# Two-layer modulated network with differential attention, spatial gating and convolution branches

A Trainium2 kernel in raw Bass, and a series of changes to it. Each change is traced through the code, then its result is given.

Each of two layers projects its normalised rows through eight of its ten weight groups, runs four attention heads, and adds the gated output projection to `X`. Sync loads each group into `wraw`; the scalar engine rounds it into `W[:, 0]` (`w_hi`), the vector engine stores the remainder in `W[:, 1]` (`w_lo`), and the tensor engine accumulates three products per block. In the head loop the tensor engine writes scores to PSUM banks 0 to 5 and passes transposes, value products and norm sums through banks 6 and 7 as numbered slots, which `slot_full`, `slot_hi` and `slot_free` hand on. Gpsimd forms the swapped rotary products and combines the upper half of each tile's probabilities, and sync moves `bz_d` and `yT_d` tiles. Everything is ordered by counting semaphores, some kept per layer (`own`) and some running through both layers (`shared`).

## The inputs

The reference program's inputs, by name, type and shape:

~~~text
x: float32 [1, 1024, 1024]
c: float32 [1, 1024]
ctx: float32 [1, 256, 1024]
c_ctx: float32 [1024]
w_mod: float32 [2, 1024, 3072]
b_mod: float32 [2, 3072]
norm_g: float32 [2, 1024]
w_in: float32 [2, 1024, 3840]
w_out: float32 [2, 1024, 1024]
sgu_norm_g: float32 [2, 256]
sgu_w: float32 [2, 4, 128, 128]
sgu_b: float32 [2, 4, 128]
lambda_q1: float32 [2, 64]
lambda_k1: float32 [2, 64]
lambda_q2: float32 [2, 64]
lambda_k2: float32 [2, 64]
subln_g: float32 [2, 128]
conv_w: float32 [2, 3, 256]
conv_b: float32 [2, 256]
final_g: float32 [1024]
~~~

## The kernel

This version passes the check below. Parts that the changes do not touch are left out, as marked.

~~~python
import math
from contextlib import ExitStack
import numpy as np
import concourse.bass as bass
from concourse import mybir
F32 = mybir.dt.float32
F32R = mybir.dt.float32r
ACT = mybir.ActivationFunctionType
ALU = mybir.AluOpType
AX = mybir.AxisListType
P = 128
D = 1024
KT = D // P
DEPTH = 2
CTX_TILES = 2
LAT_TILES = 8
TILES = CTX_TILES + LAT_TILES
ROWS = TILES * P
D_IN = 3840
GRID_W = 64
HEADS = 4
HD = 64
EPS = 1e-6
GW = 512
COL_U, COL_AZ, COL_Q, COL_K, COL_V, COL_BZ, COL_CB, COL_CX = 0, 512, 768, 1280, 1792, 2304, 2816, 3328
GROUPS = [(COL_U, 512), (COL_AZ, 256), (COL_CB, 512), (COL_CX, 512), (COL_BZ, 512),
          (COL_Q, 512), (COL_K, 512), (COL_V, 512), (0, 512), (512, 512)]
G_UV, G_AZ, G_CBC, G_CXZ, G_BZ, G_Q, G_K, G_V, G_O0, G_O1 = range(10)
NG = len(GROUPS)
NORM_CHUNKS = [(0, 2), (2, 6), (6, 10)]
SC = 1.0 / math.sqrt(HD)
V_BSH, V_BSC, V_G, V_SUB, V_CW, V_CB, V_SB, V_ROWS = 0, 8, 16, 24, 25, 31, 33, 37
def q_tiles(l):
    return list(range(TILES)) if l < DEPTH - 1 else list(range(CTX_TILES, TILES))
def row_chunks(l):
    c = [(0, 256, 0, 256), (256, 512, 1, 0), (768, 512, 2, 0)]
    return c if l < DEPTH - 1 else c[1:]
def lam_init(l):
    return 0.8 - 0.6 * math.exp(-0.3 * l)
def q_turns(l):
    return [(0, 4), (4, 8), (8, 10)] if l < DEPTH - 1 else [(2, 6), (6, 10)]
K_TURNS = [(0, 4), (4, 8), (8, 10)]
def key_turns(t):
    return [(0, 2)] if t < CTX_TILES else K_TURNS
def chunk_of(t):
    return (0, 2) if t < 2 else ((2, 6) if t < 6 else (6, 10))
def head_steps(l):
    steps, ts, rms = [], q_tiles(l), None
    for n, t in enumerate(ts):
        steps.append(("scores", t))
        if rms:
            steps.append(("rms", rms))
            rms = None
        if n:
            steps.append(("turn", ts[n - 1]))
            if chunk_of(ts[n - 1])[1] == t:
                rms = chunk_of(ts[n - 1])
                steps.append(("values", rms))
    steps += [("turn", ts[-1]), ("values", chunk_of(ts[-1])), ("rms", chunk_of(ts[-1]))]
    return steps
def head_slots(l):
    n = 2 * len(q_turns(l)) + 2 * len(K_TURNS)
    for kind, what in head_steps(l):
        n += {"scores": 0, "rms": 1, "values": 1, "turn": len(key_turns(what)) if kind == "turn" else 0}[kind]
    assert n % 2 == 0
    return n
def build(nc, x, c, ctx_in, c_ctx, w_mod, b_mod, norm_g, w_in, w_out, sgu_g, sgu_w, sgu_b,
          lq1, lk1, lq2, lk2, subln_g, conv_w, conv_b, final_g, cos_t, sin_t, out,
          x1_d, yT_d, bz_d, gate_d):
    with ExitStack() as st:
        def sb(name, shape, dt=F32):
            return st.enter_context(nc.sbuf_tensor(name, shape, dt))
        def sem(name):
            return st.enter_context(nc.semaphore(name))
        H = sb("H", [P, 2 * KT * ROWS], F32R)
        QX = sb("QX", [P, TILES * 3 * GW])
        W = sb("W", [P, 2, KT, GW], F32R)
        RAW = sb("RAW", [P, 4 * ROWS])
        SM = sb("SM", [P, 2048])
# ... lines 80 to 92 left out
        Z = sb("Z", [P, 2, 2])
        rz = sb("rz", [P, 4, 2])
        ez = sb("ez", [P, TILES])
        PS = st.enter_context(nc.psum_tensor("PS", [P, 8, 512], F32))
        PF = PS[:, :, :].rearrange("p b n -> p (b n)")
        Hs = H[:, :].rearrange("p (s k n) -> p s k n", s=2, k=KT)
        X = QX[:, 0:TILES * D].rearrange("p (r d) -> p r d", d=D)
        XT = TILES * D
# ... lines 101 to 121 left out
        mod_turned, mod_cols, gate_sums = sem("mod_turned"), sem("mod_cols"), sem("gate_sums")
        gate_rows, gate_out, bgate_in = sem("gate_rows"), sem("gate_out"), sem("bgate_in")
        w_raw, w_hi, w_lo, w_used = sem("w_raw"), sem("w_hi"), sem("w_lo"), sem("w_used")
        shared = [
            "n_sq", "n_ms", "n_root", "n_rstd", "n_xn", "n_turned", "n_hi", "n_h", "sg_ms",
            "sg_root", "sg_rstd", "sg_in", "sgw_turned", "sgw_ready", "sg_full", "sg_free",
            "ya_ready", "cc_cx", "yc_ready", "yc_out", "bz_ready", "bz_out", "rope_mul",
            "rope_swap", "rope_ready", "ctx_qk", "v_hi", "v_lo", "gate_in", "y_hi", "y_lo", "n_lo"]
        own = [
            "p_full", "p_free", "sg_sq", "sg_v", "ya_turned", "ya_cols", "conv", "slot_full",
            "slot_hi", "slot_free", "max0", "max1", "s_full0", "s_full1", "exp0", "exp1", "rz_done",
            "coef", "comb", "comb_mul", "comb_low", "q_hi", "ln_done", "yb_ready", "y_out", "bzh_in", "o_full", "o_z",
            "o_x"]
        once = [
            "f_sq", "f_ms", "f_root", "f_rstd", "f_y", "f_out", "fg_in", "x_out"]
        common = {n: sem(n) for n in shared + once}
        common["x_in"] = [sem(f"x_in{i}") for i in range(3)]
        common["y_in"] = [sem(f"y_in{i}") for i in range(4)]
        S = [{**common, **{n: sem(f"L{l}_{n}") for n in own}} for l in range(DEPTH)]
        def unit_base(l):
            nq = len(q_tiles(l))
            base, n = [], 0
            for units in (nq, nq, 4, 4, 4, nq, TILES, TILES):
                base.append(n)
                n += units
            return base + [n]
        def group_end(l, g):
            if g >= G_O0:
                return S[l]["o_full"], len(q_tiles(l)) * (g - G_O0 + 1)
            return S[l]["p_full"], unit_base(l)[g + 1]
        block = st.enter_context(nc.Block())
        @block.sync
        def _(sp):
# ... lines 155 to 167 left out
            def load_gate_bias(l):
                sp.dma_start(RAW[:, 3 * D:4 * D], b_mod[l, 2 * D:3 * D].partition_broadcast(P)).then_inc(bgate_in, 16)
            def store_gates(l):
                for j in range(2):
                    sp.wait_ge(gate_rows, 4 * l + 2 * j + 2)
                    sp.dma_start(gate_d[l, j], RAW[:, 4 * D:5 * D]).then_inc(gate_out, 16)
# ... lines 174 to 186 left out
            store_gates(1)
            def load_group(l, g):
                n = NG * l + g
                if n:
                    sp.wait_ge(w_lo, KT * n)
                else:
                    sp.wait_ge(gate_out, 16 * 2 * DEPTH)
                col, w = GROUPS[g]
                src = (w_out if g >= G_O0 else w_in)[l, :, col:col + w]
                sp.dma_start(wraw[:, :, 0:w], src.rearrange("(k p) n -> p k n", p=P)).then_inc(w_raw, 16)
            for l in range(DEPTH):
                s = S[l]
                ts = q_tiles(l)
                nq, lo_row = len(ts), ts[0] * P
                if l == 0:
                    load_group(l, G_UV)
                    sp.wait_ge(wm_used, DEPTH * KT)
                    sp.dma_start(X[:, 0:2, :], ctx_in[0].rearrange("(r p) d -> p r d", p=P)).then_inc(s["x_in"][0], 16)
                    xv = x[0].rearrange("(r p) d -> p r d", p=P)
                    sp.dma_start(X[:, 2:6, :], xv[:, 0:4, :]).then_inc(s["x_in"][1], 16)
                    sp.dma_start(X[:, 6:10, :], xv[:, 4:8, :]).then_inc(s["x_in"][2], 16)
                if l:
                    sp.wait_ge(S[l - 1]["sg_v"], len(q_tiles(l - 1)))
                sp.dma_start(sguG[:, :], sgu_g[l].partition_broadcast(P)).then_inc(s["sg_in"], 16)
                load_group(l, G_AZ)
                sp.wait_ge(s["n_lo"], 8 * len(NORM_CHUNKS) + 24 * l)
                sp.dma_start(ws_in, sgu_w[l].rearrange("h p q -> p h q")).then_inc(s["sg_in"], 16)
                load_group(l, G_CBC)
                load_group(l, G_CXZ)
                load_group(l, G_BZ)
                sp.wait_ge(s["ya_cols"], 6 if l == 0 else 4)
                for a in range(2):
                    sp.dma_start(yT_d[a, :, lo_row:ROWS].rearrange("p (r n) -> p r n", n=P),
                                 uv[:, ts[0]:TILES, 256 + P * a:256 + P * (a + 1)]).then_inc(s["y_out"], 16)
                load_group(l, G_Q)
                for i in range(2):
                    sp.wait_ge(s["yc_ready"], i + 1 + 2 * l)
                    sp.dma_start(yT_d[6 + i, :, lo_row:ROWS], SM[:, lo_row:ROWS]).then_inc(s["yc_out"], 16)
                for i in range(4):
                    sp.wait_ge(s["bz_ready"], i + 1 + 4 * l)
                    sp.dma_start(bz_d[i, :, lo_row:ROWS], bzs[:, i, lo_row:ROWS]).then_inc(s["bz_out"], 16)
                load_group(l, G_K)
                load_group(l, G_V)
                load_group(l, G_O0)
                chunks = NORM_CHUNKS if l == 0 else NORM_CHUNKS[1:]
                nch = len(chunks)
                with sp.Fori(0, HEADS) as h:
                    for i, (a, b) in enumerate(chunks):
                        sp.dma_start(SM[:, 1536:1536 + P * (b - a)],
                                     bz_d[bass.ds(h, 1), :, P * a:P * b].rearrange("o p n -> p (o n)")).then_inc(s["bzh_in"], 16)
                        sp.wait_ge(s["yb_ready"], h * nch + (i + 1))
                        sp.dma_start(yT_d[bass.ds(h + 2, 1), :, P * a:P * b].rearrange("o p n -> p (o n)"),
                                     SM[:, 1024:1024 + P * (b - a)]).then_inc(s["y_out"], 16)
                sp.wait_ge(s["y_out"], 16 * HEADS * nch + 32)
                sp.wait_ge(s["yc_out"], 32 + 32 * l)
                sp.wait_ge(s["slot_free"], HEADS * head_slots(l))
                for j in range(2):
                    sp.dma_start(SM[:, D * j:D * (j + 1)], gate_d[l, j]).then_inc(s["gate_in"], 16)
                for i in range(KT):
                    if i >= 4:
                        sp.wait_ge(s["y_lo"], i - 3 + 8 * l)
                    o = XT + ROWS * (i % 4)
                    sp.dma_start(QX[:, o + lo_row:o + ROWS], yT_d[i, :, lo_row:ROWS]).then_inc(s["y_in"][i % 4], 16)
                if l == 0:
                    x0 = S[l]["x_in"][0]
                    sp.dma_start(X[:, 0:2, :], ctx_in[0].rearrange("(r p) d -> p r d", p=P)).then_inc(x0, 16)
                    sp.dma_start(X[:, 2:10, :], x[0].rearrange("(r p) d -> p r d", p=P)).then_inc(x0, 16)
                else:
                    sp.wait_ge(S[0]["x_out"], 16 * TILES)
                    sp.dma_start(X[:, 2:10, :], x1_d[2:10].rearrange("r p d -> p r d")).then_inc(s["x_in"][0], 16)
                load_group(l, G_O1)
                if l == 0:
                    load_group(l + 1, G_UV)
                    for n, r in enumerate(ts):
                        sp.wait_ge(s["o_x"], nq + n + 1)
                        sp.dma_start(x1_d[r], X[:, r, :]).then_inc(s["x_out"], 16)
                else:
                    sp.wait_ge(s["y_lo"], KT + 8 * l)
                    sp.dma_start(QX[:, XT + 1024:XT + 2048], final_g.partition_broadcast(P)).then_inc(s["fg_in"], 16)
                    for n, r in enumerate(ts):
                        sp.wait_ge(s["f_y"], n + 1)
# ... lines 268 to 270 left out
        def _(pool):
            nc.gpsimd.memset(ident[:, :], 0.0).then_inc(ident_ready, 1)
            pool.wait_ge(ident_ready, 1)
            nc.gpsimd.affine_select(out=ident[:, :], in_=ident[:, :], compare_op=ALU.not_equal, fill=1.0,
                                    base=0, pattern=[[-1, P]], channel_multiplier=1).then_inc(ident_ready, 1)
            nc.gpsimd.memset(ones[:, :], 1.0 / P).then_inc(ident_ready, 1)
            pool.wait_ge(tab_in, 32)
            for l in range(DEPTH):
                s = S[l]
                nq, nslot = len(q_tiles(l)), head_slots(l)
                pool.wait_ge(s["p_full"], unit_base(l)[-1])
                pool.wait_ge(s["p_free"], unit_base(l)[-1])
                pool.wait_ge(w_lo, KT * (NG * l + G_O0 + 1))
                with pool.Fori(0, HEADS) as h:
                    for i in range(2):
                        if i:
                            pool.wait_ge(s["rope_ready"], h * 2 + 1 + 8 * l)
                        src = qkv[:, CTX_TILES:TILES, bass.ds(h * P + GW * i, P)].rearrange(
                            "p r (a f e) -> p r a f e", f=2, e=16)
                        dst = swap.rearrange("p r (a f e) -> p r a f e", f=2, e=16)
                        tab = sinT[:, :, :].rearrange("p r (a f e) -> p r a f e", f=2, e=16)
                        for m in range(2):
                            for f in range(2):
                                nc.gpsimd.tensor_tensor(dst[:, :, 2 * m:2 * m + 2, f, :], src[:, :, 2 * m:2 * m + 2, 1 - f, :],
                                                        tab[:, :, :, f, :], ALU.mult).then_inc(s["rope_swap"], 1)
                    for n in range(nq):
                        w = 256 if q_tiles(l)[n] < CTX_TILES else ROWS
                        b = n % 2
                        pool.wait_ge(s["coef"], h * nq + (n + 1))
                        e0, e1 = prob[:, n % 2, 0, w // 2:w], prob[:, n % 2, 1, w // 2:w]
                        nc.gpsimd.tensor_tensor(e1, e1, rz[:, 3, b:b + 1].to_broadcast([P, w - w // 2]), ALU.mult).then_inc(s["comb_mul"], 1)
                        pool.wait_ge(s["comb_mul"], h * nq + (n + 1))
                        nc.gpsimd.tensor_tensor(e0, e0, e1, ALU.add).then_inc(s["comb"], 1)
                    pool.wait_ge(s["slot_free"], h * nslot + nslot)
        @block.tensor
        def _(pe):
            mm = nc.tensor.matmul
            pe.wait_ge(ident_ready, 3)
            pe.wait_ge(vec_in, 16 * 22)
            for l in range(DEPTH):
# ... lines 311 to 335 left out
            def three(o, wt, mv, start, stop):
                mm(o, wt(0), mv(0), start=start, stop=False)
                mm(o, wt(0), mv(1), start=False, stop=False)
                return mm(o, wt(1), mv(0), start=False, stop=stop)
            def rows_unit(bank, r, w, wait_n, last_of_group):
                for k in range(KT):
                    if wait_n is not None:
                        pe.wait_ge(w_lo, wait_n + k + 1)
                    t = three(PS[:, bank, 0:w], lambda i: Hs[:, i, k, P * r:P * (r + 1)],
                              lambda i: W[:, i, k, 0:w], k == 0, k == KT - 1)
                    if last_of_group and k < KT - 1:
                        t.then_inc(w_used, 1)
                return t
            def cols_unit(bank, ct, l, wait_n, last_of_group):
                for k in range(KT):
                    if wait_n is not None:
                        pe.wait_ge(w_lo, wait_n + k + 1)
                    for r0, n, b, o in row_chunks(l):
                        t = three(PS[:, bank + b, o:o + n], lambda i: W[:, i, k, P * ct:P * (ct + 1)],
                                  lambda i: Hs[:, i, k, r0:r0 + n], k == 0, k == KT - 1)
                    if last_of_group and k < KT - 1:
                        t.then_inc(w_used, 1)
                return t
            for l in range(DEPTH):
# ... lines 360 to 431 left out
                with pe.Fori(0, G_O0 - g0) as i:
                    for r in range(TILES):
                        pe.wait_ge(s["p_free"], i * TILES + (ub[g0] + r - 4))
                        t = rows_unit(r % 5, r, GW, None if r else i * KT + KT * (NG * l + g0), r == TILES - 1)
                        t.then_inc(s["p_full"], 1)
                pe.wait_ge(s["p_free"], ub[-1])
                nslot = head_slots(l)
                with pe.Fori(0, HEADS) as h:
                    used = [0]
                    def slot():
                        n = used[0]
                        used[0] += 1
                        if n >= 2:
                            pe.wait_ge(s["slot_free"], h * nslot + (n - 1))
                        return 6 + n % 2
                    for i, turns in enumerate((q_turns(l), K_TURNS)):
                        pe.wait_ge(s["rope_ready"], h * 2 + (i + 1) + 8 * l)
                        pe.wait_ge(s["ctx_qk"], h * 2 + (i + 1) + 8 * l)
                        for m in range(2):
                            for r0, r1 in turns:
                                b = slot()
                                for r in range(r0, r1):
                                    t = nc.tensor.transpose(
                                        PS[:, b, P * (r - r0):P * (r - r0 + 1)],
                                        rope[:, i, r, P * m:P * (m + 1)], ident[:, :])
                                t.then_inc(s["slot_full"], 1)
                    nprep = used[0]
                    pe.wait_ge(s["slot_free"], h * nslot + nprep)
                    pe.wait_ge(s["v_lo"], h + 1 + 4 * l)
                    done = 0
                    for kind, what in head_steps(l):
                        if kind == "scores":
                            for m in range(2):
                                if done:
                                    pe.wait_ge(s[f"exp{m}"], h * nq + done)
                                for r0, n in (((0, 256),) if what < CTX_TILES else ((0, 512), (512, 512), (1024, 256))):
                                    o = 1536 * m + r0
                                    for part in range(2):
                                        t = mm(PF[:, o:o + n], qst[:, m, P * what:P * (what + 1)],
                                               kst[:, part, m, r0:r0 + n], start=(part == 0), stop=(part == 1))
                                t.then_inc(s[f"s_full{m}"], 1)
                            done += 1
                        if kind == "turn":
                            n = what - ts[0]
                            pe.wait_ge(s["comb"], h * nq + (n + 1))
                            pe.wait_ge(s["comb_low"], h * nq + (n + 1))
                            for k0, k1 in key_turns(what):
                                b = slot()
                                for kk in range(k0, k1):
                                    t = nc.tensor.transpose(PS[:, b, P * (kk - k0):P * (kk - k0 + 1)],
                                                            prob[:, n % 2, 0, P * kk:P * (kk + 1)], ident[:, :])
                                t.then_inc(s["slot_full"], 1)
                        if kind == "values":
                            a, e = what
                            w = P * (e - a)
                            nk = CTX_TILES if a < CTX_TILES else TILES
                            b = slot()
                            pe.wait_ge(s["slot_free"], h * nslot + (used[0] - 1))
                            for kk in range(nk):
                                t = three(PS[:, b, 0:w], lambda i: vhl[:, i, kk, :], lambda i: aT[:, i, kk, 0:w],
                                          kk == 0, kk == nk - 1)
                            t.then_inc(s["slot_full"], 1)
                        if kind == "rms":
                            a, e = what
                            w = P * (e - a)
                            b = slot()
                            pe.wait_ge(s["slot_hi"], h * nslot + (used[0] - 1))
                            pe.wait_ge(s["coef"], h * nq + (e - ts[0]))
                            if e < TILES or True:
                                pe.wait_ge(s["q_hi"], h * len(NORM_CHUNKS if l == 0 else NORM_CHUNKS[1:]) + (
                                    [c for c in (NORM_CHUNKS if l == 0 else NORM_CHUNKS[1:])].index(what) + 1))
                            mm(PS[:, b, 0:w], ones[:, :], SM[:, 0:w], start=True, stop=False, skip_group_check=True)
                            for r in range(a, e):
                                t = mm(PS[:, b, P * (r - a):P * (r - a + 1)], ez[:, r:r + 1].to_broadcast([P, P]),
                                       ident[:, :], start=False, stop=(r == e - 1), skip_group_check=True)
                            t.then_inc(s["slot_full"], 1)
                    pe.wait_ge(s["slot_free"], h * nslot + nslot)
                pe.wait_ge(s["slot_free"], HEADS * nslot)
                pe.wait_ge(s["y_lo"], KT + 8 * l)
                for g in range(2):
                    for n, r in enumerate(ts):
                        u = nq * g + n
                        if u >= 5:
                            pe.wait_ge(s["o_z"], u - 4)
                        t = rows_unit(u % 5, r, GW, KT * (NG * l + G_O0 + g) if n == 0 else None, n == nq - 1)
                        t.then_inc(s["o_full"], 1)
        @block.scalar
        def _(act):
            A = nc.scalar.activation
# ... lines 521 to 532 left out
            def split_hi(l, g):
                n = NG * l + g
                w = GROUPS[g][1]
                act.wait_ge(w_raw, 16 * (n + 1))
                for k in range(KT):
                    if n and k < KT - 1:
                        act.wait_ge(w_used, (KT - 1) * (n - 1) + k + 1)
                    elif n:
                        act.wait_ge(*group_end(*divmod(n - 1, NG)))
                    A(W[:, 0, k, 0:w], wraw[:, k, 0:w], ACT.Copy).then_inc(w_hi, 1)
            split_hi(0, G_UV)
            for l in range(DEPTH):
# ... lines 545 to 582 left out
                for g in (G_CBC, G_CXZ, G_BZ):
                    for ct in range(4):
# ... lines 585 to 591 left out
                        elif g == G_CXZ:
                            if ct < 2:
                                act.wait_ge(s["sg_full"], 8 + 8 * l)
                                A(cxz[:, ct, lo:], src, ACT.Copy).then_inc(s["p_free"], 1)
                            else:
                                act.wait_ge(s["cc_cx"], ct - 1 + 2 * l)
                                A(cxz[:, ct - 2, lo:], src, ACT.Silu).then_inc(s["p_free"], 1)
                        else:
                            if ct == 0:
                                act.wait_ge(s["y_out"], 32)
                            A(bzs[:, ct, lo:], src, ACT.Silu).then_inc(s["p_free"], 1)
                            act.wait_ge(s["p_free"], u + 1)
                            A(stat[0:1, 1, 0:1], stat[0:1, 1, 0:1], ACT.Copy).then_inc(s["bz_ready"], 1)
                        if (g, ct) == (G_CBC, 0):
                            act.wait_ge(s["sgw_turned"], 1 + 1 * l)
                            A(wsT[:, :, :], PS[:, 6, :].rearrange("p (h n) -> p h n", h=4), ACT.Copy).then_inc(s["sgw_ready"], 1)
                        if (g, ct) == (G_CXZ, 1):
                            n = 0
                            for a in range(2):
                                for r0, r1 in q_turns(l):
# ... lines 612 to 615 left out
                                    n += 1
                act.wait_ge(s["bz_out"], 64 + 64 * l)
                act.wait_ge(s["yc_out"], 32 + 32 * l)
                if l == DEPTH - 1:
                    for n, r in enumerate(ts):
# ... lines 621 to 625 left out
                with act.Fori(0, G_O0 - g0) as i:
                    for r in range(TILES):
                        if r == TILES - 1:
                            n = NG * l + g0
                            act.wait_ge(w_raw, i * 16 + 16 * (n + 2))
                            for k in range(KT):
                                if k < KT - 1:
                                    act.wait_ge(w_used, i * (KT - 1) + ((KT - 1) * n + k + 1))
                                else:
                                    act.wait_ge(s["p_full"], i * TILES + ub[g0 + 1])
                                A(W[:, 0, k, :], wraw[:, k, :], ACT.Copy).then_inc(w_hi, 1)
                        act.wait_ge(s["p_full"], i * TILES + (ub[g0] + r + 1))
                        A(qkv[:, r, bass.ds(i * GW + GW * (g0 - G_Q), GW)], PS[:, r % 5, :], ACT.Copy).then_inc(s["p_free"], 1)
                nslot = head_slots(l)
                chunks = NORM_CHUNKS if l == 0 else NORM_CHUNKS[1:]
                act.wait_ge(s["p_free"], ub[-1])
                act.wait_ge(w_lo, KT * (NG * l + G_O0 + 1))
                with act.Fori(0, HEADS) as h:
                    for i in range(2):
                        src = qkv[:, 0:CTX_TILES, bass.ds(h * P + GW * (i if l == 0 else 1), P)]
                        for m in range(2):
                            t = A(rope[:, i, 0:CTX_TILES, P * m:P * (m + 1)].rearrange("p r (d n) -> p r d n", d=2),
                                  src[:, :, HD * m:HD * (m + 1)].unsqueeze(2).to_broadcast([P, CTX_TILES, 2, HD]), ACT.Copy)
                        t.then_inc(s["ctx_qk"], 1)
                    A(vhl[:, 0, :, :], qkv[:, :, bass.ds(h * P + 2 * GW, P)], ACT.Copy).then_inc(s["v_hi"], 1)
                    n = 0
                    for i, turns in enumerate((q_turns(l), K_TURNS)):
                        for m in range(2):
                            for r0, r1 in turns:
                                act.wait_ge(s["slot_full"], h * nslot + (n + 1))
                                src = PS[:, 6 + n % 2, 0:P * (r1 - r0)]
                                if i == 0:
# ... lines 658 to 661 left out
                    for kind, what in head_steps(l):
# ... lines 663 to 669 left out
                        if kind == "turn":
                            q = (what - chunk_of(what)[0]) * P
                            for k0, k1 in key_turns(what):
                                act.wait_ge(s["slot_full"], h * nslot + (n + 1))
                                A(aT[:, 0, k0:k1, q:q + P], PS[:, 6 + n % 2, 0:P * (k1 - k0)].rearrange("p (k q) -> p k q", q=P),
                                  ACT.Copy).then_inc(s["slot_hi"], 1)
                                n += 1
                        if kind == "values":
                            w = P * (what[1] - what[0])
                            act.wait_ge(s["slot_full"], h * nslot + (n + 1))
                            A(SM[:, 0:w], PS[:, 6 + n % 2, 0:w], ACT.Square).then_inc(s["slot_hi"], 1)
                            act.wait_ge(s["slot_hi"], h * nslot + (n + 1))
                            A(stat[0:1, 1, 0:1], stat[0:1, 1, 0:1], ACT.Copy).then_inc(s["q_hi"], 1)
                            n += 1
                        if kind == "rms":
                            ch = chunks.index(what)
                            w = P * (what[1] - what[0])
                            act.wait_ge(s["slot_full"], h * nslot + (n + 1))
                            A(SM[:, 512:512 + w], PS[:, 6 + n % 2, 0:w], ACT.Ln).then_inc(s["ln_done"], 1)
                            act.wait_ge(s["ln_done"], h * len(chunks) + (ch + 1))
                            A(SM[:, 512:512 + w], SM[:, 512:512 + w], ACT.Exp, scale=-0.5).then_inc(s["slot_hi"], 1)
                            n += 1
                    act.wait_ge(s["slot_full"], h * nslot + nslot)
                act.wait_ge(s["slot_free"], HEADS * nslot)
                for i in range(KT):
                    act.wait_ge(s["y_in"][i % 4], 16 * (i // 4 + 1) + 32 * l)
                    o = XT + ROWS * (i % 4)
                    A(Hs[:, 0, i, lo:], QX[:, o + lo:o + ROWS], ACT.Copy).then_inc(s["y_hi"], 1)
                split_hi(l, G_O1)
                if l < DEPTH - 1:
                    split_hi(l + 1, G_UV)
                else:
                    for n, r in enumerate(ts):
                        act.wait_ge(s["o_x"], nq + n + 1)
                        if n:
                            act.wait_ge(s["f_sq"], n)
                        A(QX[:, XT + 2048:XT + 3072], X[:, r, :], ACT.Square, accum_out=stat[:, 0, r:r + 1]).then_inc(s["f_sq"], 1)
                        act.wait_ge(s["f_ms"], n + 1)
                        A(stat[:, 1, r:r + 1], stat[:, 1, r:r + 1], ACT.Sqrt).then_inc(s["f_root"], 1)
        @block.vector
        def _(dve):
            V = nc.vector
# ... lines 712 to 746 left out
            def split_lo(l, g):
                n = NG * l + g
                w = GROUPS[g][1]
                for k in range(KT):
                    dve.wait_ge(w_hi, KT * n + k + 1)
                    V.tensor_tensor(W[:, 1, k, 0:w], wraw[:, k, 0:w], W[:, 0, k, 0:w].bitcast(F32), ALU.subtract).then_inc(w_lo, 1)
            split_lo(0, G_UV)
            for l in range(DEPTH):
# ... lines 755 to 809 left out
                for i in range(2):
# ... lines 811 to 827 left out
                    dve.wait_ge(s["p_free"], ub[G_CXZ] + 3 + i)
                    V.tensor_tensor(acc[:, lo:], acc[:, lo:], cxz[:, i, lo:], ALU.mult).then_inc(s["yc_ready"], 1)
                split_lo(l, G_Q)
                if l == DEPTH - 1:
# ... lines 832 to 837 left out
                nslot = head_slots(l)
                chunks = NORM_CHUNKS if l == 0 else NORM_CHUNKS[1:]
                nch = len(chunks)
                dve.wait_ge(s["p_free"], ub[-1])
                dve.wait_ge(w_lo, KT * (NG * l + G_O0 + 1))
                with dve.Fori(0, HEADS) as h:
                    for i in range(2):
                        src = qkv[:, CTX_TILES:TILES, bass.ds(h * P + GW * i, P)].rearrange("p r (m n) -> p r m n", m=2)
                        for m in range(2):
                            dst = rope[:, i, CTX_TILES:TILES, P * m:P * (m + 1)].rearrange("p r (d n) -> p r d n", d=2)
                            V.tensor_tensor(dst, src[:, :, m, :].unsqueeze(2).to_broadcast([P, LAT_TILES, 2, HD]),
                                            cosT[:, :, :].unsqueeze(2).to_broadcast([P, LAT_TILES, 2, HD]), ALU.mult).then_inc(s["rope_mul"], 1)
                    dve.wait_ge(s["v_hi"], h + 1 + 4 * l)
                    V.tensor_tensor(vhl[:, 1, :, :], qkv[:, :, bass.ds(h * P + 2 * GW, P)], vhl[:, 0, :, :].bitcast(F32),
                                    ALU.subtract).then_inc(s["v_lo"], 1)
                    for i in range(2):
                        dve.wait_ge(s["rope_mul"], h * 4 + 2 * (i + 1) + 16 * l)
                        dve.wait_ge(s["rope_swap"], h * 8 + 4 * (i + 1) + 32 * l)
                        for m in range(2):
                            dst = rope[:, i, CTX_TILES:TILES, P * m:P * (m + 1)].rearrange("p r (d n) -> p r d n", d=2)
                            t = V.tensor_tensor(dst, dst, swap[:, :, HD * m:HD * (m + 1)].unsqueeze(2).to_broadcast(
                                [P, LAT_TILES, 2, HD]), ALU.add)
                        t.then_inc(s["rope_ready"], 1)
                    n = 0
                    for i, turns in enumerate((q_turns(l), K_TURNS)):
# ... lines 863 to 891 left out
                    for kind, what in head_steps(l):
# ... lines 893 to 900 left out
                        if kind == "turn":
                            q = (what - chunk_of(what)[0]) * P
                            for k0, k1 in key_turns(what):
                                dve.wait_ge(s["slot_hi"], h * nslot + (n + 1))
                                V.tensor_tensor(aT[:, 1, k0:k1, q:q + P], PS[:, 6 + n % 2, 0:P * (k1 - k0)].rearrange("p (k q) -> p k q", q=P),
                                                aT[:, 0, k0:k1, q:q + P].bitcast(F32), ALU.subtract).then_inc(s["slot_free"], 1)
                                n += 1
                        if kind == "values":
                            ch = chunks.index(what)
                            w = P * (what[1] - what[0])
                            dve.wait_ge(s["slot_hi"], h * nslot + (n + 1))
                            dve.wait_ge(s["y_out"], h * (16 * nch) + (16 * ch + 32))
                            V.tensor_scalar(SM[:, 1024:1024 + w], PS[:, 6 + n % 2, 0:w], gsub[:, l:l + 1], None, ALU.mult).then_inc(s["slot_free"], 1)
                            n += 1
                        if kind == "rms":
                            ch = chunks.index(what)
                            w = P * (what[1] - what[0])
                            o = SM[:, 1024:1024 + w]
                            dve.wait_ge(s["slot_free"], h * nslot + n)
                            dve.wait_ge(s["slot_hi"], h * nslot + (n + 1))
                            V.tensor_tensor(o, o, SM[:, 512:512 + w], ALU.mult).then_inc(s["slot_free"], 1)
                            dve.wait_ge(s["slot_free"], h * nslot + (n + 1))
                            dve.wait_ge(s["bzh_in"], h * (16 * nch) + 16 * (ch + 1))
                            V.tensor_tensor(o, o, SM[:, 1536:1536 + w], ALU.mult).then_inc(s["yb_ready"], 1)
                            n += 1
                for i in range(KT):
                    dve.wait_ge(s["y_hi"], i + 1 + 8 * l)
                    o = XT + ROWS * (i % 4)
                    V.tensor_tensor(Hs[:, 1, i, lo:], QX[:, o + lo:o + ROWS], Hs[:, 0, i, lo:].bitcast(F32), ALU.subtract).then_inc(s["y_lo"], 1)
                dve.wait_ge(s["gate_in"], 32 + 32 * l)
                dve.wait_ge(s["y_lo"], KT + 8 * l)
                dve.wait_ge(s["x_in"][0], 48 + 16 * l)
                for g in range(2):
                    for n, r in enumerate(ts):
                        if g == 0 and n == nq - 1:
                            split_lo(l, G_O1)
                        if g == 1 and n == nq - 1 and l < DEPTH - 1:
                            split_lo(l + 1, G_UV)
                        u = nq * g + n
                        z = QX[:, XT + 4096 + 512 * (u % 2):XT + 4608 + 512 * (u % 2)]
                        j = 1 if r < CTX_TILES else 0
                        dve.wait_ge(s["o_full"], u + 1)
                        if u >= 2:
                            dve.wait_ge(s["o_x"], u - 1)
                        V.tensor_tensor(z, PS[:, u % 5, :], SM[:, D * j + GW * g:D * j + GW * (g + 1)], ALU.mult).then_inc(s["o_z"], 1)
                        dve.wait_ge(s["o_z"], u + 1)
                        xs = X[:, r, GW * g:GW * (g + 1)]
                        V.tensor_tensor(xs, xs, z, ALU.add).then_inc(s["o_x"], 1)
                        if g == 1 and l == DEPTH - 1:
# ... lines 950 to 955 left out
                            V.scalar_tensor_tensor(out=X[:, r, :], in0=X[:, r, :], scalar=stat[:, 1, r:r + 1],
                                                   in1=QX[:, XT + 1024:XT + 2048], op0=ALU.mult, op1=ALU.mult).then_inc(s["f_y"], 1)
def rope_tables():
    row = np.repeat(np.arange(LAT_TILES * P // GRID_W), GRID_W).astype(np.float32)
    col = np.tile(np.arange(GRID_W), LAT_TILES * P // GRID_W).astype(np.float32)
    n = HD // 4
    inv = (np.float32(10000.0) ** (-np.arange(n, dtype=np.float32) / np.float32(n))).astype(np.float32)
    cos, sin = [], []
    for pos in (row, col):
        ang = pos[:, None] * inv
        cos += [np.cos(ang), np.cos(ang)]
        sin += [-np.sin(ang), np.sin(ang)]
    lay = lambda a: np.ascontiguousarray(np.concatenate(a, 1).astype(np.float32).reshape(LAT_TILES, P, HD).transpose(1, 0, 2))
    return lay(cos), lay(sin)
_INS = ["x", "c", "ctx", "c_ctx", "w_mod", "b_mod", "norm_g", "w_in", "w_out", "sgu_norm_g", "sgu_w", "sgu_b",
        "lambda_q1", "lambda_k1", "lambda_q2", "lambda_k2", "subln_g", "conv_w", "conv_b", "final_g"]
def kernel(**inputs):
# ... lines 973 to 977 left out
    for name, a in [(n, np.ascontiguousarray(inputs[n])) for n in _INS] + [("cos_t", cos), ("sin_t", sin)]:
        arrays[f"in_{name}"] = a
        args.append(nc.dram_tensor(f"in_{name}", a.shape, mybir.dt.from_np(a.dtype), kind="ExternalInput").ap())
    args.append(nc.dram_tensor("out_0", (1, LAT_TILES * P, D), F32, kind="ExternalOutput").ap())
    for name, shape in (("x1_d", (TILES, P, D)), ("yT_d", (KT, P, ROWS)), ("bz_d", (HEADS, P, ROWS)),
                        ("gate_d", (DEPTH, 2, P, D))):
        args.append(nc.dram_tensor(name, shape, F32, kind="Internal").ap())
# ... lines 985 to 988 left out
~~~

## The check

Each version is built for the chip and then run in the instruction-level simulator with its race detector on. The run must end, and the outputs must be finite and agree with the reference within bounds. A version can fail by a data race (a PSUM bank conflict among them), a semaphore race, a deadlock, NaN or inf, wrong values, a read of memory that it has not written, or a refusal by the build. The simulator fills memory that was never written with NaN and refuses most reads of bytes that still belong to an earlier tile.

## Change 1, to the kernel above

~~~diff
--- before.py
+++ after.py
@@ -256,7 +256,6 @@
                     sp.dma_start(X[:, 2:10, :], x1_d[2:10].rearrange("r p d -> p r d")).then_inc(s["x_in"][0], 16)
                 load_group(l, G_O1)
                 if l == 0:
-                    load_group(l + 1, G_UV)
                     for n, r in enumerate(ts):
                         sp.wait_ge(s["o_x"], nq + n + 1)
                         sp.dma_start(x1_d[r], X[:, r, :]).then_inc(s["x_out"], 16)
@@ -282,9 +281,9 @@
                 pool.wait_ge(s["p_free"], unit_base(l)[-1])
                 pool.wait_ge(w_lo, KT * (NG * l + G_O0 + 1))
                 with pool.Fori(0, HEADS) as h:
+                    pool.wait_ge(s["slot_free"], h * nslot)
                     for i in range(2):
-                        if i:
-                            pool.wait_ge(s["rope_ready"], h * 2 + 1 + 8 * l)
+                        pool.wait_ge(s["rope_ready"], h * 2 + i + 8 * l)
                         src = qkv[:, CTX_TILES:TILES, bass.ds(h * P + GW * i, P)].rearrange(
                             "p r (a f e) -> p r a f e", f=2, e=16)
                         dst = swap.rearrange("p r (a f e) -> p r a f e", f=2, e=16)
~~~

The change drops sync's `load_group(l + 1, G_UV)` at the end of layer 0 and has gpsimd wait on `slot_free` and `rope_ready` before writing `swap` in each head. Two things are to be checked: whether `rope_ready` reaches each count that gpsimd now waits for, and whether `w_raw` still reaches the count that `split_hi(l + 1, G_UV)` waits for.

`rope_ready` is shared by both layers; the vector engine adds 2 per head, 8 per layer. Gpsimd waits for `h * 2 + i + 8 * l`, at most 15 of 16. At `i` = 0 that covers finished heads only. At `i` = 1 it adds one rotation, which needs from gpsimd only the four `rope_swap` products already issued. `slot_free` at `h * nslot` repeats the wait that closed the previous head. This place holds.

Each load adds 16 to `w_raw`. Layer 0 now issues ten, 160 in all. `split_hi(l + 1, G_UV)` has `n` = 10 and waits for 176. In layer 1 `load_group(l, G_UV)` stands under `if l == 0:`, so the next load is `G_AZ`.

Before it, sync must pass `sp.wait_ge(s["o_x"], nq + n + 1)` at 20. The vector engine calls `split_lo(l + 1, G_UV)` before unit 19, with `o_x` at 19, and waits for `w_hi` at 81 while the scalar engine has made 80. Scalar waits for sync, sync for vector, vector for scalar. The `G_AZ` load would next need `w_lo` at 88, from that same split.

Verdict: it deadlocks.

Result: the version deadlocked.

~~~text
DeadlockException: Deadlock detected!
simulate(): machine quiescent with 13 timeline(s) still parked — deadlock:
  Core 0: DVE waits for ACT, ACT waits for SP, SP waits for DVE.
  The program has branches, so an instruction said to be still to come may never run.
  Core 0: DVE is stuck at I-8847 (TensorTensor, kernel.py:751): w_hi (Sem123) is 80 and must be >= 81. ACT I-7100 (Activation, kernel.py:541) would add 1, but comes 1 instruction after I-7099, where ACT is stuck; 71 more instructions would add to it.
  Core 0: ACT is stuck at I-7099 (EventSemaphore, just before kernel.py:541): w_raw (Sem122) is 160 and must be >= 176. SP I-248 (DMACopy, kernel.py:196) would add 16, but comes 2 instructions after I-244, where SP is stuck; 8 more in
~~~

## Change 2, to the kernel above

~~~diff
--- before.py
+++ after.py
@@ -462,8 +462,7 @@
                     for kind, what in head_steps(l):
                         if kind == "scores":
                             for m in range(2):
-                                if done:
-                                    pe.wait_ge(s[f"exp{m}"], h * nq + done)
+                                pe.wait_ge(s[f"exp{m}"], h * nq + done)
                                 for r0, n in (((0, 256),) if what < CTX_TILES else ((0, 512), (512, 512), (1024, 256))):
                                     o = 1536 * m + r0
                                     for part in range(2):
@@ -505,7 +504,6 @@
                                 t = mm(PS[:, b, P * (r - a):P * (r - a + 1)], ez[:, r:r + 1].to_broadcast([P, P]),
                                        ident[:, :], start=False, stop=(r == e - 1), skip_group_check=True)
                             t.then_inc(s["slot_full"], 1)
-                    pe.wait_ge(s["slot_free"], h * nslot + nslot)
                 pe.wait_ge(s["slot_free"], HEADS * nslot)
                 pe.wait_ge(s["y_lo"], KT + 8 * l)
                 for g in range(2):
~~~

The change makes the tensor engine's `exp0`/`exp1` wait unconditional before every `scores` step and removes its `slot_free` wait at the end of each head. Two things are to be checked: whether a new head's first two `slot()` banks have been fully read before its transposes overwrite them, and whether the count `h * nq + done` at `done` zero is met by the preceding heads' steps.

`nslot` is 44 in layer 0 and 38 in layer 1. A head's last two slots, `values` and `rms`, therefore take banks 6 and 7, and the next head's slots 0 and 1 take them again without a `slot_free` wait. `head_steps` ends on `rms`, where the vector engine waits `dve.wait_ge(s["slot_free"], h * nslot + (n + 1))` with `n` = `nslot` - 1. The scalar reads come earlier, through `slot_hi`. Only then does the vector engine enter the next head and add to `rope_ready`, and the tensor engine waits `pe.wait_ge(s["rope_ready"], h * 2 + (i + 1) + 8 * l)` before its first `slot()`. Both banks have been read.

`exp0` and `exp1` are per layer. Each head has `nq` `scores` steps, 10 or 8. The existing wait at `done` = 1 asks for `h * nq + 1` when exactly that many steps have been issued, so one step gives one count. At `done` = 0 the count is `h * nq`: zero in head 0, and later the steps of finished heads, none of which needs the new head. After the loop, `HEADS * nslot` still guards the output units.

Verdict: it passes the check.

Result: the version passed the check.

## Change 3, on top of change 2

~~~diff
--- before.py
+++ after.py
@@ -125,12 +125,12 @@
         shared = [
             "n_sq", "n_ms", "n_root", "n_rstd", "n_xn", "n_turned", "n_hi", "n_h", "sg_ms",
             "sg_root", "sg_rstd", "sg_in", "sgw_turned", "sgw_ready", "sg_full", "sg_free",
-            "ya_ready", "cc_cx", "yc_ready", "yc_out", "bz_ready", "bz_out", "rope_mul",
+            "ya_ready", "ya_out", "cc_cx", "yc_ready", "yc_out", "bz_ready", "bz_out", "rope_mul",
             "rope_swap", "rope_ready", "ctx_qk", "v_hi", "v_lo", "gate_in", "y_hi", "y_lo", "n_lo"]
         own = [
             "p_full", "p_free", "sg_sq", "sg_v", "ya_turned", "ya_cols", "conv", "slot_full",
             "slot_hi", "slot_free", "max0", "max1", "s_full0", "s_full1", "exp0", "exp1", "rz_done",
-            "coef", "comb", "comb_mul", "comb_low", "q_hi", "ln_done", "yb_ready", "y_out", "bzh_in", "o_full", "o_z",
+            "coef", "comb", "comb_mul", "comb_low", "q_hi", "ln_done", "yb_ready", "yb_out", "bzh_in", "o_full", "o_z",
             "o_x"]
         once = [
             "f_sq", "f_ms", "f_root", "f_rstd", "f_y", "f_out", "fg_in", "x_out"]
@@ -217,7 +217,7 @@
                 sp.wait_ge(s["ya_cols"], 6 if l == 0 else 4)
                 for a in range(2):
                     sp.dma_start(yT_d[a, :, lo_row:ROWS].rearrange("p (r n) -> p r n", n=P),
-                                 uv[:, ts[0]:TILES, 256 + P * a:256 + P * (a + 1)]).then_inc(s["y_out"], 16)
+                                 uv[:, ts[0]:TILES, 256 + P * a:256 + P * (a + 1)]).then_inc(s["ya_out"], 16)
                 load_group(l, G_Q)
                 for i in range(2):
                     sp.wait_ge(s["yc_ready"], i + 1 + 2 * l)
@@ -232,12 +232,14 @@
                 nch = len(chunks)
                 with sp.Fori(0, HEADS) as h:
                     for i, (a, b) in enumerate(chunks):
+                        sp.wait_ge(s["yb_ready"], h * nch + i)
                         sp.dma_start(SM[:, 1536:1536 + P * (b - a)],
                                      bz_d[bass.ds(h, 1), :, P * a:P * b].rearrange("o p n -> p (o n)")).then_inc(s["bzh_in"], 16)
                         sp.wait_ge(s["yb_ready"], h * nch + (i + 1))
                         sp.dma_start(yT_d[bass.ds(h + 2, 1), :, P * a:P * b].rearrange("o p n -> p (o n)"),
-                                     SM[:, 1024:1024 + P * (b - a)]).then_inc(s["y_out"], 16)
-                sp.wait_ge(s["y_out"], 16 * HEADS * nch + 32)
+                                     SM[:, 1024:1024 + P * (b - a)]).then_inc(s["yb_out"], 16)
+                sp.wait_ge(s["yb_out"], 16 * HEADS * nch)
+                sp.wait_ge(s["ya_out"], 32 + 32 * l)
                 sp.wait_ge(s["yc_out"], 32 + 32 * l)
                 sp.wait_ge(s["slot_free"], HEADS * head_slots(l))
                 for j in range(2):
@@ -443,6 +445,8 @@
                         used[0] += 1
                         if n >= 2:
                             pe.wait_ge(s["slot_free"], h * nslot + (n - 1))
+                        elif n == 0:
+                            pe.wait_ge(s["slot_free"], h * nslot)
                         return 6 + n % 2
                     for i, turns in enumerate((q_turns(l), K_TURNS)):
                         pe.wait_ge(s["rope_ready"], h * 2 + (i + 1) + 8 * l)
@@ -596,7 +600,7 @@
                                 A(cxz[:, ct - 2, lo:], src, ACT.Silu).then_inc(s["p_free"], 1)
                         else:
                             if ct == 0:
-                                act.wait_ge(s["y_out"], 32)
+                                act.wait_ge(s["ya_out"], 32 + 32 * l)
                             A(bzs[:, ct, lo:], src, ACT.Silu).then_inc(s["p_free"], 1)
                             act.wait_ge(s["p_free"], u + 1)
                             A(stat[0:1, 1, 0:1], stat[0:1, 1, 0:1], ACT.Copy).then_inc(s["bz_ready"], 1)
@@ -639,6 +643,7 @@
                 act.wait_ge(s["p_free"], ub[-1])
                 act.wait_ge(w_lo, KT * (NG * l + G_O0 + 1))
                 with act.Fori(0, HEADS) as h:
+                    act.wait_ge(s["slot_full"], h * nslot)
                     for i in range(2):
                         src = qkv[:, 0:CTX_TILES, bass.ds(h * P + GW * (i if l == 0 else 1), P)]
                         for m in range(2):
@@ -683,11 +688,11 @@
                             ch = chunks.index(what)
                             w = P * (what[1] - what[0])
                             act.wait_ge(s["slot_full"], h * nslot + (n + 1))
+                            act.wait_ge(s["yb_ready"], h * len(chunks) + ch)
                             A(SM[:, 512:512 + w], PS[:, 6 + n % 2, 0:w], ACT.Ln).then_inc(s["ln_done"], 1)
                             act.wait_ge(s["ln_done"], h * len(chunks) + (ch + 1))
                             A(SM[:, 512:512 + w], SM[:, 512:512 + w], ACT.Exp, scale=-0.5).then_inc(s["slot_hi"], 1)
                             n += 1
-                    act.wait_ge(s["slot_full"], h * nslot + nslot)
                 act.wait_ge(s["slot_free"], HEADS * nslot)
                 for i in range(KT):
                     act.wait_ge(s["y_in"][i % 4], 16 * (i // 4 + 1) + 32 * l)
@@ -839,6 +844,7 @@
                 dve.wait_ge(s["p_free"], ub[-1])
                 dve.wait_ge(w_lo, KT * (NG * l + G_O0 + 1))
                 with dve.Fori(0, HEADS) as h:
+                    dve.wait_ge(s["slot_full"], h * nslot)
                     for i in range(2):
                         src = qkv[:, CTX_TILES:TILES, bass.ds(h * P + GW * i, P)].rearrange("p r (m n) -> p r m n", m=2)
                         for m in range(2):
@@ -907,7 +913,7 @@
                             ch = chunks.index(what)
                             w = P * (what[1] - what[0])
                             dve.wait_ge(s["slot_hi"], h * nslot + (n + 1))
-                            dve.wait_ge(s["y_out"], h * (16 * nch) + (16 * ch + 32))
+                            dve.wait_ge(s["yb_out"], h * (16 * nch) + 16 * ch)
                             V.tensor_scalar(SM[:, 1024:1024 + w], PS[:, 6 + n % 2, 0:w], gsub[:, l:l + 1], None, ALU.mult).then_inc(s["slot_free"], 1)
                             n += 1
                         if kind == "rms":
~~~

The change splits `y_out` into a shared `ya_out` and a per-layer `yb_out`, moves the scalar engine's head-end wait to the head's start, puts waits there for the vector and tensor engines too, and adds `yb_ready` waits. Two things are to be checked: whether every wait on `ya_out` and `yb_out` names the count its stores produce in each layer, and whether the new `yb_ready`, `slot_full` and `slot_free` waits can all be met without a cycle.

`ya_out` runs through both layers and takes two stores of 16 per layer, reaching 32 and then 64. Both of its waits name `32 + 32 * l`. `yb_out` is per layer and takes 16 per chunk and head: 192 for three chunks, 128 for two, which is `16 * HEADS * nch`. The vector engine's `h * (16 * nch) + 16 * ch` counts exactly the stores before its chunk, so `SM[:, 1024:1024 + w]` is rewritten after the previous store has landed.

`yb_ready` gains `nch` per head. Sync's new wait for `h * nch + i` repeats the count it passed before the preceding store. The scalar engine's wait before `ACT.Ln` names the chunks before its own; their last multiply needs that chunk's own `slot_hi` and a `bzh_in` load, which sync issues once the chunk before it is done. Nothing there needs the later `Ln`.

The head-start waits name `h * nslot`, zero in head 0 and then only slots of finished heads. Those of the scalar and vector engines keep `rope` and `vhl` from being rewritten under the tensor engine's reads; the tensor engine's own keeps its first two slots off banks 6 and 7 until these are free. After the loop, the scalar engine still waits for `slot_free` at `HEADS * nslot`.

Verdict: it passes the check.

Result: the version passed the check.

## Change 4, on top of change 3

~~~diff
--- before.py
+++ after.py
@@ -258,7 +258,6 @@
                     sp.dma_start(X[:, 2:10, :], x1_d[2:10].rearrange("r p d -> p r d")).then_inc(s["x_in"][0], 16)
                 load_group(l, G_O1)
                 if l == 0:
-                    load_group(l + 1, G_UV)
                     for n, r in enumerate(ts):
                         sp.wait_ge(s["o_x"], nq + n + 1)
                         sp.dma_start(x1_d[r], X[:, r, :]).then_inc(s["x_out"], 16)
@@ -284,9 +283,9 @@
                 pool.wait_ge(s["p_free"], unit_base(l)[-1])
                 pool.wait_ge(w_lo, KT * (NG * l + G_O0 + 1))
                 with pool.Fori(0, HEADS) as h:
+                    pool.wait_ge(s["slot_free"], h * nslot)
                     for i in range(2):
-                        if i:
-                            pool.wait_ge(s["rope_ready"], h * 2 + 1 + 8 * l)
+                        pool.wait_ge(s["rope_ready"], h * 2 + i + 8 * l)
                         src = qkv[:, CTX_TILES:TILES, bass.ds(h * P + GW * i, P)].rearrange(
                             "p r (a f e) -> p r a f e", f=2, e=16)
                         dst = swap.rearrange("p r (a f e) -> p r a f e", f=2, e=16)
@@ -303,7 +302,6 @@
                         nc.gpsimd.tensor_tensor(e1, e1, rz[:, 3, b:b + 1].to_broadcast([P, w - w // 2]), ALU.mult).then_inc(s["comb_mul"], 1)
                         pool.wait_ge(s["comb_mul"], h * nq + (n + 1))
                         nc.gpsimd.tensor_tensor(e0, e0, e1, ALU.add).then_inc(s["comb"], 1)
-                    pool.wait_ge(s["slot_free"], h * nslot + nslot)
         @block.tensor
         def _(pe):
             mm = nc.tensor.matmul
~~~

The change removes sync's `load_group(l + 1, G_UV)` from layer 0 and replaces gpsimd's head-end `slot_free` wait with waits on `slot_free` and `rope_ready` before `swap` is written. Two things are to be checked: whether each layer 1 weight group still has a load behind the `w_raw` count its split awaits, and whether `swap` is overwritten only after the vector engine has read it.

Every `load_group` adds 16 to `w_raw`, and group `n` is split after `16 * (n + 1)`. Layer 0 issues ten loads, 160. Layer 1 skips `G_UV`, because that call stands under `if l == 0:`, and issues nine more: 304 in all against 320 for the last split. Nothing loads group 10, for which `split_hi(l + 1, G_UV)` waits at 176.

The next load is layer 1's `G_AZ`, behind sync's ten stores to `x1_d`; the tenth waits for `o_x` at 20. The vector engine runs `split_lo(l + 1, G_UV)` just before unit 19, when `o_x` is 19, and there it needs `w_hi` at 81. The scalar engine has made 80 and is held at `w_raw` 176. Sync waits for vector, vector for scalar, scalar for sync.

For `swap`, the vector engine's adds read it and the second add of each `i` increments `rope_ready`. Gpsimd writes pass `i` after `h * 2 + i + 8 * l`, the count of all earlier passes, and starts a head after `slot_free` at `h * nslot`. That order holds in layer 0's heads, and the run then stops in the circle above.

Verdict: it deadlocks.

Result: the version deadlocked.

~~~text
DeadlockException: Deadlock detected!
simulate(): machine quiescent with 13 timeline(s) still parked — deadlock:
  Core 0: SP waits for DVE, DVE waits for ACT, ACT waits for SP.
  The program has branches, so an instruction said to be still to come may never run.
  Core 0: SP is stuck at I-248 (DMACopy, kernel.py:263): L0_o_x (Sem202) is 19 and must be >= 20. DVE I-8871 (TensorTensor, kernel.py:950) would add 1, but comes 10 instructions after I-8852, where DVE is stuck.
  Core 0: DVE is stuck at I-8852 (TensorTensor, kernel.py:753): w_hi (Sem123) is 80 and must be >= 81. ACT I-7104 (Activation, kernel.py:542) would add 1, but comes 1 instruction after I-7103, where ACT is stuck; 71 more instructions would add to it.
  Core 0: ACT is stuck
~~~
